# Transformer layer with mLSTM and differential attention branches and gated feed-forward

A Trainium2 kernel in raw Bass, and a series of changes to it. Each change is traced through the code, then its result is given.

Weights stream through a ring of four slots; the Scalar engine rounds each unit into `w_hi`, the Vector engine subtracts to get `w_lo`, and the Tensor engine sums three products per tile so that the result stays close to fp32. The mixing stage runs four turns of 64 units; eight units form one column chunk, and chunks alternate between `ps` banks 0 and 1 and banks 2 and 3, while scores and head values use banks 4 to 7. In each turn `qT` and `kT` first hold part of the attention projections and later the convolved queries and keys of the recurrent branch. The later stages gate and add the branches, project them, and run a gated feed-forward layer. Each engine runs its own program, and counting semaphores such as `hi_done`, `lo_done`, `pe_done`, `read_act`, `qk_lo` and `qk_ready` order them.

## The inputs

The reference program's inputs, by name, type and shape:

~~~text
x: float32 [1, 256, 2048]
g_pre_mix: float32 [1, 2048]
w_in: float32 [1, 2048, 18448]
b_gates: float32 [1, 16]
m_conv_w: float32 [1, 4, 4096]
m_conv_b: float32 [1, 4096]
m_head_norm: float32 [1, 2048]
lambda_q1: float32 [1, 128]
lambda_k1: float32 [1, 128]
lambda_q2: float32 [1, 128]
lambda_k2: float32 [1, 128]
a_head_norm: float32 [1, 2048]
w_branch_m: float32 [1, 2048, 2048]
w_branch_a: float32 [1, 2048, 2048]
w_out: float32 [1, 2048, 2048]
g_post_mix: float32 [1, 2048]
g_pre_ffn: float32 [1, 2048]
w_up: float32 [1, 2048, 11264]
ffn_conv_w: float32 [1, 3, 11264]
ffn_conv_b: float32 [1, 11264]
w_down: float32 [1, 5632, 2048]
g_post_ffn: float32 [1, 2048]
~~~

## The kernel

This version passes the check below. Parts that the changes do not touch are left out, as marked.

~~~python
from contextlib import ExitStack
import numpy as np
import concourse.bass as bass
from concourse import mybir
F32 = mybir.dt.float32
F32R = mybir.dt.float32r
ALU = mybir.AluOpType
ACT = mybir.ActivationFunctionType
AX_X = mybir.AxisListType.X
ds = bass.ds
P = 128
T = 256
TB = T // P
D = 2048
KT = D // P
HEADS = 8
HD = D // HEADS
QKD = 128
DFF = 5632
FT = DFF // P
CHUNK = 64
V_PITCH = HD + 4
AT_TWO, AT_ONE, AT_LAST, AT_ALL = V_PITCH, P + 4, 2 * V_PITCH, 2 * V_PITCH + 2 * (P + 4)
EPS = 1e-6
LAM_INIT = 0.2
SCALE_A = float(QKD) ** -0.5
M_Q, M_K, M_V, M_O = 0, D, 2 * D, 3 * D
M_IF = 4 * D
A_Q = M_IF + 2 * HEADS
A_K, A_V, G_M, G_A = A_Q + D, A_Q + 2 * D, A_Q + 3 * D, A_Q + 4 * D
RING = 4
UNIT = 1024
PITCH = UNIT + 32
LOOKAHEAD = 3
UNITS_CHUNK = KT // 2
TURNS_MIX, U_MIX = 4, 8 * UNITS_CHUNK
TURNS_BR, U_BR = 4, 3 * UNITS_CHUNK
TURNS_OUT, U_OUT = KT // 4, 8
TURNS_UP, U_UP = DFF // 512, 2 * UNITS_CHUNK
TURNS_DOWN, U_DOWN = FT // 4, 8
BASE_MIX = 0
BASE_BR = BASE_MIX + TURNS_MIX * U_MIX
BASE_OUT = BASE_BR + TURNS_BR * U_BR
BASE_UP = BASE_OUT + TURNS_OUT * U_OUT
BASE_DOWN = BASE_UP + TURNS_UP * U_UP
UNITS = BASE_DOWN + TURNS_DOWN * U_DOWN
def away(u):
    return u % RING * PITCH
def level_h(u):
    return u % RING * PITCH + (-16 if u % 2 else 16)
def level_ks(u):
    return u % RING * PITCH + (0 if u % 2 else 32)
def home_mix(u):
    return level_h(u) if u % U_MIX // UNITS_CHUNK in (2, 5) else away(u)
C_GPM, C_GMH, C_GAH, C_GPF = 0, 16, 32, 48
C_GB = 64
C_MCW, C_MCB = 65, 193
C_FCW, C_FCB = 225, 489
C_ALL = 577
C_WITH_GATES = C_ALL + KT * 2 * HEADS
C_EARLY = 128
F_ROW, LO_ROW = 32, 64
X_MS, X_RS, S_MS, S_RS = 0, 6, 8, 13
HALF = D // 2
PIECES = ((0, 0, HALF), (0, HALF, HALF), (1, 0, HALF), (1, HALF, HALF // 2), (1, HALF + HALF // 2, HALF // 2))
PIECES_EARLY = (0, 1, 3)
ROW_PIECES = ((0, 0, HALF), (0, HALF, HALF)) + tuple((1, c, HALF // 2) for c in range(0, D, HALF // 2))
QUARTER = D // 4
PIECES_OF = [[i for i, p in enumerate(PIECES) if p[0] == b] for b in range(TB)]
ROW_PIECES_OF = [[i for i, p in enumerate(ROW_PIECES) if p[0] == b] for b in range(TB)]
S_ID, S_ALIBI, S_TRI, S_SLOPE, S_ALL = 0, 128, 512, 640, 648
# ... lines 72 to 93 left out
def build_layer(nc, x, w_in, w_branch_m, w_branch_a, w_out, g_post_mix, w_up, w_down, g_post_ffn,
# ... lines 95 to 105 left out
    rows_dram = nc.dram_tensor("rows_dram", [3, HEADS, T], F32, kind="Internal").ap()
    ctx = ExitStack()
    with ctx:
        def sb(name, shape, dt=F32, stack=ctx):
            return stack.enter_context(nc.sbuf_tensor(name, shape, dt))
        def sem(name):
            return ctx.enter_context(nc.semaphore(name))
# ... lines 113 to 133 left out
        sb("v_shift", [P, 16], stack=heads)
        v_lo = sb("v_lo", [P, TB, 2, V_PITCH], F32R, stack=heads)
        og = sb("og", [P, 4, T], stack=heads)
        neg_g = sb("neg_g", [P, HEADS, T], stack=heads)
        prob = sb("prob", [P, 4, 384], stack=heads)
        at_hi = sb("at_hi", [P, AT_ALL], F32R, stack=heads)
        sb("on_shift", [P, 16], stack=heads)
        with ExitStack() as under_on:
            at_lo = sb("at_lo", [P, AT_ALL], F32R, stack=under_on)
        with ExitStack() as under_on:
            m_k0 = sb("m_k0", [P, 2, 4, P], F32R, stack=under_on)
        on = sb("on", [P, TB, 2, HD], stack=heads)
        um = sb("um", [P, 2, TB, HEADS], stack=heads)
        lam = sb("lam", [P, 4], stack=heads)
        ss = sb("ss", [P, 16], stack=heads)
        mx = sb("mx", [P, 2, 2, 2], stack=heads)
        sm = sb("sm", [P, 2, 2, 2], stack=heads)
        den2 = sb("den2", [P, 2, 2], stack=heads)
        floor2 = sb("floor2", [P, 2, 2], stack=heads)
        heads.close()
# ... lines 154 to 169 left out
        ps = ctx.enter_context(nc.psum_tensor("ps", [P, 8, 512], F32))
# ... lines 171 to 202 left out
        lam_dots = sem("lam_dots")
        lam_exp = sem("lam_exp")
        lam_ready = sem("lam_ready")
        read_act = sem("read_act")
        read_dve = sem("read_dve")
        conv_bias = sem("conv_bias")
        conv_sum = sem("conv_sum")
        conv_tanh = sem("conv_tanh")
        qk_ready = sem("qk_ready")
        qk_lo = sem("qk_lo")
        mq_hi = sem("mq_hi")
        mk_hi = sem("mk_hi")
        m_lo = sem("m_lo")
        v_lo_done = sem("v_lo_done")
        a_score = sem("a_score")
        a_max = sem("a_max")
        a_exp = sem("a_exp")
        a_prob = sem("a_prob")
        a_probT = sem("a_probT")
        a_probT_sb = sem("a_probT_sb")
        a_at_lo = sem("a_at_lo")
        a_num = sem("a_num")
# ... lines 225 to 270 left out
        def tile_bank(k):
            return 7 if k == 0 else (2, 3, 4, 5, 6, 2, 3, 4)[k // 2]
        def two_blocks(at):
            return at[:, 0:2 * AT_TWO].rearrange("p (j c) -> p j c", j=2)[:, :, 0:2 * P]
        def last_block(at):
            return at[:, AT_LAST:AT_ALL].rearrange("p (j c) -> p j c", j=2)[:, :, 0:P]
        def block(at, j, part):
            c = AT_LAST + j * AT_ONE if part == 2 else j * AT_TWO + part * P
            return at[:, c:c + P]
# ... lines 280 to 288 left out
        def ends_group(k):
            return k == 0 or k % 2 == 1
        def begins_group(k):
            return k == 1 or k % 2 == 0
        def groups_with(count, k):
            return count // KT * 9 + (k + 1 if k < 2 else k // 2 + 2)
        def piece(tensor, i):
            b, c0, n = PIECES[i]
            return tensor[:, b, c0:c0 + n]
        def row_piece(tensor, i, pieces=ROW_PIECES):
            b, c0, n = pieces[i]
            return tensor[:, b, c0:c0 + n]
        def ps_piece(i):
            b, c0, n = PIECES[i]
            return ps[:, 4 * b + c0 // 512:4 * b + (c0 + n) // 512, :].rearrange("p b c -> p (b c)")
        def rows_place(u, by_halves):
            return (u % 4, u // 4) if by_halves else (u // 2, u % 2)
        def last_split(u):
            if u < RING:
                return w_hi[:, level_ks(u):level_ks(u) + UNIT], w_lo[:, level_ks(u):level_ks(u) + UNIT]
            return h_units[0][:, u % RING, :], h_units[1][:, u % RING, :]
# ... lines 310 to 315 left out
        def units_done(n):
            return n + 1 + RING
        @program.sync
        def _(sp):
            def load(n, slot, dst_src):
                sp.wait_ge(raw_free, n + 1)
                dst, src = dst_src
                sp.dma_start(dst, src).then_inc(raw_loaded[slot], 16)
            def chunk_unit(u, view, col):
                k = 2 * (u % UNITS_CHUNK)
                return raw[:, u % RING, :].rearrange("p (k c) -> p k c", k=2), view[:, k:k + 2, ds(col, 512)]
# ... lines 327 to 373 left out
        def _(pool):
            steps = [0]
            def then(ins):
                steps[0] += 1
                ins.then_inc(pool_step, 1)
                pool.wait_ge(pool_step, steps[0])
            def root(out_ap, in_ap, eps):
                n = out_ap.shape[1]
                nc.gpsimd.tensor_tensor(out_ap, in_ap, terms[:, eps, 0:n], ALU.add)
                pool.drain()
                return nc.gpsimd.tensor_tensor(out_ap, out_ap, terms[:, 0, 0:n], ALU.pow)
# ... lines 385 to 391 left out
            PADS = 128
# ... lines 393 to 396 left out
            def inverse_root(b, column, ready, count, out_column, done):
                pool.wait_ge(ready, count)
                nc.gpsimd.tensor_tensor(stat[:, out_column + b:out_column + b + 1], stat[:, column:column + 1],
                                        terms[:, 0, 0:1], ALU.pow).then_inc(done, 1)
# ... lines 401 to 448 left out
        def _(scalar):
            def copy(out_ap, in_ap, scale=1.0):
                return nc.scalar.activation(out_ap, in_ap, ACT.Copy, scale=scale)
            def split(n4, n, slot, at):
                scalar.wait_ge(raw_loaded[slot], n4 * 16 + 16)
                scalar.wait_ge(pe_done, n + 1)
                copy(w_hi[:, at:at + UNIT], raw[:, slot, :]).then_inc(hi_done, 1)
            def split_ahead(turn, per_turn, base, u, home):
                u += LOOKAHEAD
                split(turn * (per_turn // RING) + (base + u) // RING, turn * per_turn + (base + u), u % RING, home(u))
            def banks(lo, n, k):
                return ps[:, lo:lo + n, :].rearrange("p b (t c) -> p (b t) c", c=k)
            def norm_tiles(count, gain, between):
# ... lines 462 to 470 left out
            def split_first(c, done):
                if c:
                    scalar.wait_ge(raw_loaded[0], 16)
                at = away(0) + c
                copy(w_hi[:, at:at + 512], raw[:, 0, c:c + 512]).then_inc(done, 1)
            def squares(src, i, place, scratch, column, done):
                b, c0, n = place
                nc.scalar.activation(scratch[:, b * D + c0:b * D + c0 + n], src, ACT.Square, scale=float(D) ** -0.5,
                                     accum_out=stat[:, column + i:column + i + 1]).then_inc(done, 1)
# ... lines 480 to 488 left out
            copy(hm_hi[:, :, 0:HEADS], wif_raw[:, :, 0:HEADS])
            copy(hm_hi[:, :, F_ROW:F_ROW + HEADS], wif_raw[:, :, HEADS:]).then_inc(wif_h, 1)
            scalar.wait_ge(first_loaded, 16)
            scalar.wait_ge(pe_done, 1)
# ... lines 493 to 506 left out
            def gate_exponents():
                scalar.wait_ge(gates_sb, 1)
                nc.scalar.activation(gate_log, fT, ACT.Abs)
                scalar.drain()
                nc.scalar.activation(gate_log, gate_log, ACT.Exp, scale=-1.0)
                scalar.wait_ge(lam_dots, 1)
                nc.scalar.activation(lam[:, 0:2], lam[:, 0:2], ACT.Exp).then_inc(lam_exp, 1)
                scalar.drain()
                nc.scalar.activation(gate_log, gate_log, ACT.Ln, bias=1.0).then_inc(gates_log, 1)
                scalar.wait_ge(chan_loaded, 32)
                scalar.wait_ge(chan_ready, 1)
            def conv_terms(g, c, pair, dst, tiles):
                for t in tiles:
                    tile = g * 4 + (t + (KT if c == 4 else 0))
# ... lines 521 to 524 left out
            def mix_turn(g, first):
                for u in range(U_MIX):
                    if u or not first:
                        split_ahead(g, U_MIX, BASE_MIX, u, home_mix)
                    if first and u == 3:
                        gate_rows()
                    if first and u == 5:
                        gate_exponents()
                    if u == 7:
                        scalar.wait_ge(pe_done, g * U_MIX + units_done(u))
                        copy(qT[:, :, 0:P], banks(0, 2, T)[:, :, 0:P])
                        copy(hm_hi[:, ds(g * 4, 4), 0:P], banks(0, 2, T)[:, :, P:T]).then_inc(read_act, 1)
                    if u == 15:
                        scalar.wait_ge(pe_done, g * U_MIX + units_done(u))
                        copy(kT[:, :, 0:P], banks(2, 2, T)[:, :, 0:P])
                        copy(ha_hi[:, ds(g * 4, 4), :], banks(2, 2, T)).then_inc(read_act, 1)
                    if u == 23:
                        scalar.wait_ge(pe_done, g * U_MIX + units_done(u))
                        copy(v_hi[:, :, :, 0:HD], ps[:, 0:2, :].rearrange("p b (j c) -> p b j c", j=2)).then_inc(read_act, 1)
                    if u in (20, 22):
                        j = (u - 20) // 2
                        scalar.wait_ge(a_max, g * 2 + (j + 1))
                        for m in range(2):
                            for blk, (c0, c1) in enumerate(((0, 128), (128, 384))):
                                ins = nc.scalar.activation(prob[:, 2 * j + m, c0:c1], prob[:, 2 * j + m, c0:c1], ACT.Exp,
# ... lines 550 to 552 left out
                    if u == 25:
                        scalar.wait_ge(a_probT, g + 1)
                        copy(two_blocks(at_hi), ps[:, 4:6, 0:2 * P])
                        copy(last_block(at_hi), ps[:, 4:6, 2 * P:3 * P]).then_inc(a_probT_sb, 1)
                    if u == 28:
                        scalar.wait_ge(a_num, g + 1)
                        for j in range(2):
                            for b in range(TB):
                                ins = nc.scalar.activation(on[:, b, j, :], ps[:, 6 + j, b * HD:b * HD + HD], ACT.Square,
                                                           scale=float(HD) ** -0.5, accum_out=ss[:, 2 * j + b:2 * j + b + 1])
                        ins.then_inc(a_ss, 1)
                    if u == 36:
                        scalar.wait_ge(qk_ready, g * 2 + 1)
                        copy(lam[:, 3:4], qT[:, 0, 0:1])
                        copy(hm_hi[:, ds(g * 4, 4), :], qT[:]).then_inc(mq_hi, 1)
                    if u == 44:
                        scalar.wait_ge(qk_ready, g * 2 + 2)
                        copy(m_k0[:, 0, :, :], kT[:, :, 0:P]).then_inc(mk_hi, 1)
                    if u == 37:
                        scalar.wait_ge(a_onT, g + 1)
                        for t in range(4):
                            ins = nc.scalar.activation(ha_hi[:, ds(g * 4 + t, 1), :],
                                                       ps[:, 4 + t // 2:5 + t // 2, t % 2 * T:t % 2 * T + T], ACT.Copy,
                                                       scale=chan[:, ds(g * 4 + (C_GAH + t), 1)])
                        ins.then_inc(a_hi, 1)
                    if u in (31, 32, 39, 40):
                        c = 3 if u < 35 else 4
# ... lines 580 to 596 left out
                    if u == 47:
                        scalar.wait_ge(pe_done, g * U_MIX + units_done(u))
                        copy(v_hi[:, :, :, 0:HD], ps[:, 2:4, :].rearrange("p b (j c) -> p b j c", j=2)).then_inc(read_act, 1)
                    if u == 48:
                        scalar.wait_ge(m_at, g + 1)
                        copy(two_blocks(at_hi), prob[:, 2:4, 0:2 * P])
                        copy(last_block(at_hi), prob[:, 2:4, 2 * P:3 * P]).then_inc(m_at_hi, 1)
                    if u == 52:
                        scalar.wait_ge(m_num, g + 1)
# ... lines 606 to 612 left out
                    if u == 55:
                        scalar.wait_ge(pe_done, g * U_MIX + units_done(u))
                        nc.scalar.activation(og[:], banks(0, 2, T), ACT.Tanh, scale=0.5).then_inc(read_act, 1)
                    if u == 59:
                        scalar.wait_ge(m_gated, g + 2)
# ... lines 618 to 622 left out
                    if u == 63:
                        scalar.wait_ge(pe_done, g * U_MIX + units_done(u))
                        nc.scalar.activation(gm[:, ds(g * 4, 4), :], banks(2, 2, T), ACT.Tanh, scale=0.5).then_inc(read_act, 1)
            mix_turn(0, True)
            with scalar.Fori(1, TURNS_MIX) as g:
                mix_turn(g, False)
            def first_tiles(src, scale, ready):
                scalar.wait_ge(*ready)
                for k in range(RING):
                    copy(ks_hi[:, k:k + 1, :], src[:, k:k + 1, :], scale=scale).then_inc(ks_h, 1)
            def branch_turn(g, last):
                for u in range(U_BR):
                    split_ahead(g, U_BR, BASE_BR, u, away)
                    if u == 7:
                        scalar.wait_ge(pe_done, g * U_BR + units_done(BASE_BR + u))
                        scalar.wait_ge(y_ready, g + 1)
                        nc.scalar.activation(ga[:], banks(4, 2, T), ACT.Tanh, scale=0.5).then_inc(ga_read, 1)
                    if last and u == 11:
                        first_tiles(y, 0.5, (y_ready, 2))
# ... lines 642 to 644 left out
            def split_last(first_unit, u):
                n = first_unit + u
                scalar.wait_ge(raw_loaded[u % RING], n // RING * 16 + 16)
                if u < RING:
                    scalar.wait_ge(pe_done, n + 1)
                copy(last_split(u)[0], raw[:, u % RING, :]).then_inc(hi_done, 1)
            def rows_phase(turns, per_turn, base, src, scale, src_ready, then_load, rest=None):
                if rest:
                    rest()
                def turn(g, first, last):
                    for u in range(per_turn):
# ... lines 656 to 663 left out
                        if k:
                            copy(ks_hi[:, k % RING:k % RING + 1, :], src[:, ds(g * 4 + k, 1), :], scale=scale).then_inc(ks_h, 1)
                turn(0, True, False)
                with scalar.Fori(1, turns - 1) as g:
                    turn(g, False, False)
                turn(turns - 1, False, True)
            def load_residual():
                scalar.dma_start(x1[:], x_v).then_inc(xres_loaded, 16)
                scalar.dma_start(gpost[:, 0, :], g_post_mix[0].partition_broadcast(P)).then_inc(gpost_loaded, 16)
# ... lines 673 to 681 left out
            def residual_squares(i):
                scalar.wait_ge(x1_ready, i + 1)
                squares(row_piece(x1, i), i, ROW_PIECES[i], act_flat[:, TB * D:], X_MS, x_ms)
            def first_up_split(u):
                scalar.wait_ge(raw_loaded[u], BASE_UP // RING * 16 + 16)
                copy(w_hi[:, away(u):away(u) + UNIT], raw[:, u, :]).then_inc(hi_done, 1)
            output_squares(0, 0)
            output_squares(1, 0)
# ... lines 690 to 699 left out
            norm_tiles(KT, C_GPF, {10: lambda: first_up_split(3)})
            def up_terms(g, first_tile, pair, dst):
                for t in range(4):
                    tile = g * 4 + (first_tile + t)
# ... lines 704 to 707 left out
            def value_terms(g):
                scalar.wait_ge(pe_done, g * U_UP + units_done(BASE_UP + U_UP - 1))
                up_terms(g, FT, 1, gate[:, 4:8, :])
# ... lines 711 to 733 left out
            def load_gain():
                scalar.dma_start(gpost[:, 0, :], g_post_ffn[0].partition_broadcast(P)).then_inc(gpost_loaded, 16)
# ... lines 736 to 740 left out
        def _(vec):
            def stt(out_ap, in0, scalar, in1, op0, op1):
                return nc.vector.scalar_tensor_tensor(out=out_ap, in0=in0, scalar=scalar, in1=in1, op0=op0, op1=op1)
            def split(n, slot, at):
                vec.wait_ge(hi_done, n + 1)
                nc.vector.tensor_tensor(w_lo[:, at:at + UNIT], raw[:, slot, :],
                                        w_hi[:, at:at + UNIT].bitcast(F32), ALU.subtract).then_inc(lo_done, 1)
            def split_ahead(turn, per_turn, base, u, home):
                u += LOOKAHEAD
                split(turn * per_turn + (base + u), u % RING, home(u))
            def norm_tiles(count, gain, between):
                for k in range(KT):
# ... lines 753 to 756 left out
                    stt(h_lo[:, k, :], ps[:, tile_bank(k), k % 2 * T:k % 2 * T + T], chan[:, gain + k:gain + k + 1],
                        h_hi[:, k, :].bitcast(F32), ALU.mult, ALU.subtract).then_inc(h_done, 1)
            nc.vector.sem_inc(raw_free, RING)
            for starts_at_one in (m_gated, y_ready, bm_read, ba_read, gate_read, val_read, act_ready):
                nc.vector.sem_inc(starts_at_one, 1)
            def partial_sum(pieces, column, ready, before, j):
                first = stat[:, column + pieces[0]:column + pieces[0] + 1]
                vec.wait_ge(ready, before + pieces[j] + 1)
                nc.vector.tensor_scalar(first, first, stat[:, column + pieces[j]:column + pieces[j] + 1], None, ALU.add)
                vec.drain()
            def full_sum(pieces, column, ready, before, done):
                first = stat[:, column + pieces[0]:column + pieces[0] + 1]
                i = pieces[-1]
                vec.wait_ge(ready, before + i + 1)
                nc.vector.tensor_scalar(first, first, stat[:, column + i:column + i + 1], EPS, ALU.add, ALU.add).then_inc(done, 1)
            def mean_square(pieces, column, ready, before, done):
                for j in range(1, len(pieces) - 1):
                    partial_sum(pieces, column, ready, before, j)
                full_sum(pieces, column, ready, before, done)
            def normed(b, dst, src, count, columns):
                vec.wait_ge(x_rs, count + b + 1)
                for c0, c1 in columns:
                    nc.vector.tensor_scalar(dst[:, b, c0:c1], src[:, b, c0:c1], stat[:, X_RS + b:X_RS + b + 1], None,
                                            ALU.mult).then_inc(xn_ready[b], 1)
# ... lines 781 to 791 left out
            def split_first(c, hi, lo):
                at = away(0) + c
                vec.wait_ge(hi, 1)
                nc.vector.tensor_tensor(w_lo[:, at:at + 512], raw[:, 0, c:c + 512], w_hi[:, at:at + 512].bitcast(F32),
                                        ALU.subtract).then_inc(lo, 1)
            def split_second_half():
                normed(1, gm_rows, gm_rows, 0, (Q1,))
                split_first(512, hi_done, lo_done)
                wif_parts()
            def split_one():
                split(1, 1, away(1))
                normed(0, gm_rows, gm_rows, 0, (Q2,))
                normed(1, gm_rows, gm_rows, 0, (Q2,))
            def split_two():
                split(2, 2, away(2))
                normed(0, gm_rows, gm_rows, 0, (Q3,))
                normed(1, gm_rows, gm_rows, 0, (Q3,))
# ... lines 809 to 817 left out
            def gate_sums():
                vec.wait_ge(gates_lo, 1)
                nc.vector.tensor_tensor(iT, ps[0:HEADS, 7, 0:T], iT, ALU.add)
                nc.vector.tensor_tensor(fT, ps[F_ROW:F_ROW + HEADS, 7, 0:T], f_lo, ALU.add).then_inc(gates_sb, 1)
            lams = on[:].rearrange("p a b c -> p (a b c)")
            def lambda_dots():
                nc.vector.tensor_scalar(chan[:, C_GMH:C_GMH + KT], chan[:, C_GMH:C_GMH + KT], 0.5, None, ALU.mult)
                nc.vector.tensor_scalar(chan[:, C_GAH:C_GAH + KT], chan[:, C_GAH:C_GAH + KT], 1.0 - LAM_INIT, None,
                                        ALU.mult).then_inc(chan_ready, 1)
                vec.wait_ge(lam_loaded, 16)
                nc.vector.tensor_tensor(lams[:, 512:768], lams[:, 0:256], lams[:, 256:512], ALU.mult)
                vec.drain()
                nc.vector.reduce_sum(lam[:, 0:2], lams[:, 512:768].rearrange("p (a c) -> p a c", a=2), AX_X).then_inc(lam_dots, 1)
            def lambda_full():
                vec.wait_ge(lam_exp, 1)
                stt(lam[:, 2:3], lam[:, 1:2], -LAM_INIT, lam[:, 0:1], ALU.add, ALU.subtract)
                vec.wait_ge(chan_loaded, 32)
                vec.wait_ge(tables_loaded, 16)
            alibi = shp[:, S_ALIBI:S_ALIBI + 384].unsqueeze(1).broadcast_to([P, 2, 384])
            tri = shp[:, S_TRI:S_TRI + P].unsqueeze(1).broadcast_to([P, 2, P])
            flat = prob[:].rearrange("p a b -> p (a b)")
            def tiles_of(pair):
                return ps[:, 2 * pair:2 * pair + 2, :].rearrange("p b (t c) -> p (b t) c", c=T)
            def conv_taps(g, c, pair, dst, tiles, taps, first_tile, weight, stride):
                for j in range(1, taps):
                    for t in tiles:
                        tile = g * 4 + (first_tile + t)
                        off = t % 2 * T
                        ins = stt(dst[:, t, j:], ps[:, 2 * pair + t // 2, off:off + T - j],
                                  chan[:, ds(tile + (weight + (taps - 1 - j) * stride), 1)], dst[:, t, j:], ALU.mult, ALU.add)
                    if j < taps - 1:
                        vec.drain()
                return ins
            def mix_turn(g, first):
                for u in range(U_MIX):
                    if u or not first:
                        split_ahead(g, U_MIX, BASE_MIX, u, home_mix)
                    if first and u == 3:
                        gate_sums()
                    if first and u == 4:
                        lambda_dots()
                    if first and u == 7:
                        lambda_full()
                    if u == 8:
                        vec.wait_ge(read_act, g * 6 + 3)
                        nc.vector.tensor_tensor(hm_lo[:, ds(g * 4, 4), 0:P], tiles_of(0)[:, :, P:T],
                                                hm_hi[:, ds(g * 4, 4), 0:P].bitcast(F32), ALU.subtract).then_inc(qk_lo, 1)
                    if u == 15:
                        vec.wait_ge(read_act, g * 6 + 4)
                        nc.vector.tensor_tensor(ha_lo[:, ds(g * 4, 4), :], tiles_of(1),
                                                ha_hi[:, ds(g * 4, 4), :].bitcast(F32), ALU.subtract).then_inc(qk_lo, 1)
                    if u == 37:
                        vec.wait_ge(mq_hi, g + 1)
                        nc.vector.tensor_tensor(hm_lo[:, ds(g * 4, 4), :], qT[:], hm_hi[:, ds(g * 4, 4), :].bitcast(F32),
                                                ALU.subtract).then_inc(m_lo, 1)
                    if u == 45:
                        vec.wait_ge(mk_hi, g + 1)
                        nc.vector.tensor_tensor(m_k0[:, 1, :, :], kT[:, :, 0:P], m_k0[:, 0, :, :].bitcast(F32),
                                                ALU.subtract).then_inc(m_lo, 1)
                    if u in (18, 20):
                        j = (u - 18) // 2
                        vec.wait_ge(a_score, g * 2 + (j + 1))
                        stt(prob[:, 2 * j:2 * j + 2, :], alibi, shp[:, ds(g * 2 + (S_SLOPE + j), 1)],
                            ps[:, 4 + 2 * j:6 + 2 * j, 0:384], ALU.mult, ALU.add)
                        vec.drain()
                        nc.vector.reduce_max(mx[:, j, 0, :], prob[:, 2 * j:2 * j + 2, 0:128], AX_X)
                        nc.vector.reduce_max(mx[:, j, 1, :], prob[:, 2 * j:2 * j + 2, 128:384], AX_X)
                        vec.drain()
# ... lines 886 to 899 left out
                    if u in (24, 48):
                        vec.wait_ge(read_act, g * 6 + (5 if u == 24 else 6))
                        rows = ps[:, 0:2, :] if u == 24 else ps[:, 2:4, :]
                        nc.vector.tensor_tensor(v_lo[:, :, :, 0:HD], rows.rearrange("p b (j c) -> p b j c", j=2),
                                                v_hi[:, :, :, 0:HD].bitcast(F32), ALU.subtract).then_inc(v_lo_done, 1)
                    if u == 26:
                        vec.wait_ge(a_probT_sb, g + 1)
                        nc.vector.tensor_tensor(two_blocks(at_lo), ps[:, 4:6, 0:2 * P], two_blocks(at_hi).bitcast(F32), ALU.subtract)
                        nc.vector.tensor_tensor(last_block(at_lo), ps[:, 4:6, 2 * P:3 * P], last_block(at_hi).bitcast(F32),
                                                ALU.subtract).then_inc(a_at_lo, 1)
                    if u == 49:
                        vec.wait_ge(m_at_hi, g + 1)
                        nc.vector.tensor_tensor(two_blocks(at_lo), prob[:, 2:4, 0:2 * P], two_blocks(at_hi).bitcast(F32), ALU.subtract)
                        nc.vector.tensor_tensor(last_block(at_lo), prob[:, 2:4, 2 * P:3 * P], last_block(at_hi).bitcast(F32),
                                                ALU.subtract).then_inc(m_at_lo, 1)
                    if u == 29:
                        vec.wait_ge(a_rs, g + 1)
# ... lines 917 to 928 left out
                    if u in (31, 33, 39, 41):
# ... lines 930 to 934 left out
                        if t0 == 2:
                            vec.drain().then_inc(read_dve, 1)
                    if u in (35, 44):
                        dst = (qT if u == 35 else kT)[:].rearrange("p t c -> p (t c)")
                        vec.wait_ge(conv_tanh, g * 2 + (1 if u == 35 else 2))
                        stt(dst, flat[:, 0:4 * T], 1.0, dst, ALU.add, ALU.mult).then_inc(qk_ready, 1)
                    if u == 44:
                        vec.drain()
# ... lines 943 to 966 left out
                    if u == 59:
                        vec.wait_ge(m_onT, g + 1)
                        vec.wait_ge(read_act, g * 6 + 7)
                        stt(flat[:, 0:4 * T].rearrange("p (a b) -> p a b", a=2), og[:].rearrange("p (a t) c -> p a (t c)", a=2),
                            1.0, ps[:, 4:6, :], ALU.add, ALU.mult).then_inc(m_gated, 1)
# ... lines 972 to 981 left out
            def halves(ap):
                return ap.rearrange("p (a t) c -> p a (t c)", a=2)
# ... lines 984 to 989 left out
            def tile_rest(src, scale, k, slot, count):
                vec.wait_ge(ks_h, count)
                stt(ks_lo[:, slot:slot + 1, :], src[:, k, :], scale, ks_hi[:, slot:slot + 1, :].bitcast(F32),
                    ALU.mult, ALU.subtract).then_inc(ks_done, 1)
            def first_tiles(src, scale, tiles_before):
                for k in range(RING):
                    tile_rest(src, scale, slice(k, k + 1), k, tiles_before + k + 1)
            def branch_turn(g, last):
                for u in range(U_BR):
# ... lines 999 to 1001 left out
                    if u == 15:
                        vec.wait_ge(pe_done, g * U_BR + units_done(BASE_BR + u))
                        vec.wait_ge(read_act, 6 * TURNS_MIX + 2)
                        stt(halves(y[:, ds(g * 4, 4), :]), halves(gm[:, ds(g * 4, 4), :]), 1.0, ps[:, 0:2, :],
                            ALU.add, ALU.mult).then_inc(bm_read, 1)
# ... lines 1007 to 1011 left out
            def split_last(first_unit, u):
                vec.wait_ge(hi_done, first_unit + u + 1)
                hi, lo = last_split(u)
                nc.vector.tensor_tensor(lo, raw[:, u % RING, :], hi.bitcast(F32), ALU.subtract).then_inc(lo_done, 1)
            def rows_phase(turns, per_turn, base, src, scale, tiles_before, rest, late_rest=None):
                rest()
# ... lines 1018 to 1033 left out
            def gain_piece(i, phase):
                b, c0, n = PIECES[i]
                vec.wait_ge(ms_piece, phase * len(PIECES) + i + 1)
                nc.vector.tensor_tensor(piece(xn, i), ps_piece(i), gpost[:, 0, c0:c0 + n], ALU.mult).then_inc(gained, 1)
# ... lines 1038 to 1064 left out
            def third_quarters():
                normed(0, xn, x1, TB, (Q2,))
                normed(1, xn, x1, TB, (Q2,))
            def second_split():
                split(BASE_UP + 1, 1, away(1))
                normed(0, xn, x1, TB, (Q3,))
                normed(1, xn, x1, TB, (Q3,))
            norm_tiles(KT, C_GPF, {2: third_quarters, 4: second_split,
                                   6: lambda: split(BASE_UP + 2, 2, away(2)), 8: lambda: split(BASE_UP + 3, 3, away(3))})
            def value_head(g):
                vec.wait_ge(up_bias, g * 4 + 3)
                conv_taps(g, 1, 1, gate[:, 4:8, :], (0, 1), 3, FT, C_FCW, 88)
# ... lines 1077 to 1117 left out
        def _(pe):
            def three(out_ap, stat_hi, stat_lo, mov_hi, mov_lo, start, stop):
                nc.tensor.matmul(out_ap, stat_hi, mov_hi, start=start, stop=False, skip_group_check=True)
                nc.tensor.matmul(out_ap, stat_hi, mov_lo, start=False, stop=False, skip_group_check=True)
                return nc.tensor.matmul(out_ap, stat_lo, mov_hi, start=False, stop=stop, skip_group_check=True)
            def ready(n):
                pe.wait_ge(lo_done, n + 1 + RING)
            def unit_channels(u, pair, a_hi_t, a_lo_t, rows=range(2)):
                for kk in rows:
                    k = 2 * (u % UNITS_CHUNK) + kk
                    for t in range(4):
                        c = away(u) + kk * 512 + t * P
                        last = three(ps[:, 2 * pair + t // 2, t % 2 * T:t % 2 * T + T],
                                     w_hi[:, c:c + P], w_lo[:, c:c + P], a_hi_t[:, k, :], a_lo_t[:, k, :],
                                     start=k == 0 and t % 2 == 0, stop=k == KT - 1)
                if 1 in rows:
                    last.then_inc(pe_done, 1)
            def unit_tokens(u, pair):
                for kk in range(2):
                    k = 2 * (u % UNITS_CHUNK) + kk
# ... lines 1138 to 1143 left out
            EARLY, FIRST = 10, 8
# ... lines 1145 to 1153 left out
            def again(src, times, tiles):
                for i in range(times):
                    k = 1 + i % (tiles - 1)
                    nc.tensor.transpose(ps[:, tile_bank(k), k % 2 * T:k % 2 * T + P], src[:, 0, k * P:(k + 1) * P], ident)
# ... lines 1158 to 1179 left out
            def heads_out():
                for t in range(4):
                    for b in range(TB):
                        last = nc.tensor.transpose(ps[:, 4 + t // 2, t % 2 * T + b * P:t % 2 * T + (b + 1) * P],
                                                   on[:, b, t // 2, t % 2 * P:(t % 2 + 1) * P], ident)
                return last
# ... lines 1186 to 1194 left out
            GATE_TILES = {1: range(4), 2: range(4, 8), 3: range(8, KT)}
# ... lines 1196 to 1200 left out
            for g in range(TURNS_MIX):
                for u in range(U_MIX):
                    c = u // UNITS_CHUNK
                    if u % UNITS_CHUNK == 0:
                        if c in (4, 7):
                            pe.wait_ge(v_lo_done, g * 2 + (1 if c == 4 else 2))
                        if c in (5, 6):
                            pe.wait_ge(read_dve, g * 2 + (c - 4))
                        else:
                            pe.wait_ge(read_act, g * 6 + (c + 1 if c < 5 else 6))
                        if c in (2, 3):
                            pe.wait_ge(qk_lo, g * 2 + (c - 1))
                    if g == 0 and u in GATE_TILES:
                        if u == 1:
                            pe.wait_ge(wif_ready, 1)
                        for k in GATE_TILES[u]:
                            last = gate_tile(k)
                        if k == KT - 1:
                            last.then_inc(gates_psum, 1)
                    if g == 0 and u == 0:
                        pe.wait_ge(first_lo, 1)
# ... lines 1222 to 1235 left out
                    if g == 0 and u == 2:
                        tiles_before(gm_rows, 0, 2)
                    ready(g * U_MIX + (BASE_MIX + u))
                    if c in (2, 5):
                        unit_tokens(u, c % 2)
                    else:
                        unit_channels(u, c % 2, h_hi, h_lo)
                    if u == 17:
                        pe.wait_ge(read_act, g * 6 + 4)
                        pe.wait_ge(qk_lo, g * 2 + 2)
                        pe.wait_ge(m_gated, g + 1)
                        pe.wait_ge(gates_sb, 1)
                        for j in range(2):
                            for m in range(2):
                                q, k = qT[:, 2 * j + m, :], kT[:, 2 * j + m, :]
                                t = 4 * g + 2 * j + m
                                bank = 4 + 2 * j + m
                                three(ps[:, bank, P:P + T], hm_hi[:, t, 0:P], hm_lo[:, t, 0:P], ha_hi[:, t, :], ha_lo[:, t, :],
                                      start=True, stop=True)
                                last = nc.tensor.matmul(ps[:, bank, 0:P], q[:, 0:P], k[:, 0:P], start=True, stop=True)
                            last.then_inc(a_score, 1)
                    if u == 24:
                        pe.wait_ge(a_prob, g * 2 + 2)
                        for j in range(2):
                            for b in range(3):
                                last = nc.tensor.transpose(ps[:, 4 + j, b * P:(b + 1) * P], prob[:, 2 * j, b * P:(b + 1) * P], ident)
                        last.then_inc(a_probT, 1)
                    if u == 27:
                        pe.wait_ge(a_at_lo, g + 1)
                        pe.wait_ge(v_lo_done, g * 2 + 1)
                        for j in range(2):
                            last = head_values(j, lambda b: ps[:, 6 + j, b * HD:(b + 1) * HD])
                        last.then_inc(a_num, 1)
                    if u == 34:
                        pe.wait_ge(a_on, g + 1)
                        heads_out().then_inc(a_onT, 1)
                    if u == 46:
                        pe.wait_ge(qk_ready, g * 2 + 2)
                        pe.wait_ge(m_lo, g * 2 + 2)
                        pe.wait_ge(a_done, g + 1)
                        for j in range(2):
                            for dt in range(2):
                                t = 2 * j + dt
                                three(ps[:, 4 + j, 0:T], m_k0[:, 0, t, :], m_k0[:, 1, t, :], hm_hi[:, 4 * g + t, :],
                                      hm_lo[:, 4 * g + t, :], start=dt == 0, stop=dt == 1)
                            for dt in range(2):
                                last = nc.tensor.matmul(ps[:, 4 + j, T:T + P], kT[:, 2 * j + dt, P:T], qT[:, 2 * j + dt, P:T],
                                                        start=dt == 0, stop=dt == 1)
                        last.then_inc(m_score, 1)
                    if u == 51:
                        pe.wait_ge(m_at_lo, g + 1)
                        pe.wait_ge(v_lo_done, g * 2 + 2)
                        for j in range(2):
                            last = head_values(j, lambda b: ps[:, 4 + 2 * j + b, 0:HD + 2])
                        last.then_inc(m_num, 1)
                    if u == 58:
                        pe.wait_ge(m_on, g + 1)
                        heads_out().then_inc(m_onT, 1)
            with pe.Fori(0, TURNS_BR) as g:
                for u in range(U_BR):
# ... lines 1296 to 1299 left out
                    if u == 8:
                        pe.wait_ge(bm_read, g + 1)
                        pe.wait_ge(read_act, 6 * TURNS_MIX + 1)
                        pe.wait_ge(m_done, TURNS_MIX)
                    if u == 16:
                        pe.wait_ge(ba_read, g + 1)
                        pe.wait_ge(read_act, 6 * TURNS_MIX + 2)
                        pe.wait_ge(a_done, TURNS_MIX)
                    ready(g * U_BR + (BASE_BR + u))
                    unit_channels(u, (2, 0, 1)[c], *((h_hi, h_lo), (hm_hi, hm_lo), (ha_hi, ha_lo))[c])
            def rows_unit(u, b, first, last, banks=range(2)):
                kslot, half = rows_place(u, first or last)
                at = away(u) if first and u < LOOKAHEAD else level_ks(u)
# ... lines 1313 to 1324 left out
            def rows_phase(turns, per_turn, base, tiles_before, bank_waits):
# ... lines 1326 to 1341 left out
                for i, (b, c0, n) in enumerate(PIECES):
                    banks = range(c0 % HALF // 512, (c0 % HALF + n) // 512)
                    for u in range(c0 // HALF * RING, (c0 // HALF + 1) * RING):
                        if b == 0:
                            waits(turns - 1, u, False, True)
                        ins = rows_unit(u, b, False, True, banks)
                        if i not in PIECES_EARLY:
# ... lines 1349 to 1386 left out
            def down_banks(half):
                pe.wait_ge(*((gate_read, 2 * TURNS_UP + 1) if half == 0 else (val_read, TURNS_UP + 1)))
            rows_phase(TURNS_DOWN, U_DOWN, BASE_DOWN, KT, down_banks)
_INS = ['x', 'w_in', 'w_branch_m', 'w_branch_a', 'w_out', 'g_post_mix', 'w_up', 'w_down', 'g_post_ffn']
def kernel(**inputs):
# ... lines 1392 to 1400 left out
    for name, a in laid.items():
        arrays[f"in_{name}"] = a
        args.append(nc.dram_tensor(f"in_{name}", a.shape, mybir.dt.from_np(a.dtype), kind="ExternalInput").ap())
    args.append(nc.dram_tensor("out", (1, T, D), F32, kind="ExternalOutput").ap())
# ... lines 1405 to 1408 left out
~~~

## The check

Each version is built for the chip and then run in the instruction-level simulator with its race detector on. The run must end, and the outputs must be finite and agree with the reference within bounds. A version can fail by a data race (a PSUM bank conflict among them), a semaphore race, a deadlock, NaN or inf, wrong values, a read of memory that it has not written, or a refusal by the build. The simulator fills memory that was never written with NaN and refuses most reads of bytes that still belong to an earlier tile.

## Change 1, to the kernel above

~~~diff
--- before.py
+++ after.py
@@ -1248,10 +1248,8 @@
                         for j in range(2):
                             for m in range(2):
                                 q, k = qT[:, 2 * j + m, :], kT[:, 2 * j + m, :]
-                                t = 4 * g + 2 * j + m
                                 bank = 4 + 2 * j + m
-                                three(ps[:, bank, P:P + T], hm_hi[:, t, 0:P], hm_lo[:, t, 0:P], ha_hi[:, t, :], ha_lo[:, t, :],
-                                      start=True, stop=True)
+                                nc.tensor.matmul(ps[:, bank, P:P + T], q[:, P:T], k[:, 0:T], start=True, stop=True)
                                 last = nc.tensor.matmul(ps[:, bank, 0:P], q[:, 0:P], k[:, 0:P], start=True, stop=True)
                             last.then_inc(a_score, 1)
                     if u == 24:
@@ -1271,16 +1269,13 @@
                         heads_out().then_inc(a_onT, 1)
                     if u == 46:
                         pe.wait_ge(qk_ready, g * 2 + 2)
-                        pe.wait_ge(m_lo, g * 2 + 2)
                         pe.wait_ge(a_done, g + 1)
                         for j in range(2):
-                            for dt in range(2):
-                                t = 2 * j + dt
-                                three(ps[:, 4 + j, 0:T], m_k0[:, 0, t, :], m_k0[:, 1, t, :], hm_hi[:, 4 * g + t, :],
-                                      hm_lo[:, 4 * g + t, :], start=dt == 0, stop=dt == 1)
-                            for dt in range(2):
-                                last = nc.tensor.matmul(ps[:, 4 + j, T:T + P], kT[:, 2 * j + dt, P:T], qT[:, 2 * j + dt, P:T],
-                                                        start=dt == 0, stop=dt == 1)
+                            for s in range(2):
+                                for dt in range(2):
+                                    last = nc.tensor.matmul(ps[:, 4 + j, (0, 256)[s]:(256, 384)[s]],
+                                                            kT[:, 2 * j + dt, s * P:(s + 1) * P], qT[:, 2 * j + dt, s * P:T],
+                                                            start=dt == 0, stop=dt == 1)
                         last.then_inc(m_score, 1)
                     if u == 51:
                         pe.wait_ge(m_at_lo, g + 1)
~~~

The change replaces the hi/lo `three` products of both score stages with single fp32 matmuls on `qT` and `kT`, and drops the wait on `m_lo`. Two things are to be checked: whether every column of `qT` and `kT` that the `u == 17` matmuls read holds this turn's projection by then, and whether reads and writes formerly ordered through `m_lo` stay ordered.

At `u == 7` the Scalar engine runs `copy(qT[:, :, 0:P], ...)`, which fills columns 0 to 127 of each 256-column tile; columns P:T of that projection go to `hm_hi`. At `u == 15` `kT` also receives only 0:P. The full-width Vector write `stt(dst, ...)` stands at `u == 35`, behind `vec.wait_ge(a_score, g * 2 + (j + 1))` at `u == 18`, and `a_score` is raised by the `u == 17` matmuls themselves. Scalar's convolution trips stand behind `scalar.wait_ge(a_probT, g + 1)` at `u == 25`, raised by the Tensor engine at its `u == 24`.

On turn 0 the first matmul, j = m = 0, therefore takes `q[:, P:T]` from 128 unwritten columns of `qT`. Its `k[:, 0:T]` reaches into the unwritten half of `kT` in the same instruction.

At `u == 46` the new matmuls read only `qT` and `kT`, both covered by `qk_ready` at `g * 2 + 2`. The Vector reads at `u == 37` and `u == 45` precede its `m_gated` increment at `u == 59`, which Scalar awaits before the next turn's copies. That place holds; the first reads unwritten memory.

Verdict: it reads memory that it has not written, or goes out of bounds.

Result: the version read memory that it had not written, or went out of bounds.

~~~text
RuntimeError: Attempt to read data for sbuf tensor qT (id: 20) accessed memory that's uninitialized
~~~

## Change 2, to the kernel above

~~~diff
--- before.py
+++ after.py
@@ -209,6 +209,7 @@
         conv_sum = sem("conv_sum")
         conv_tanh = sem("conv_tanh")
         qk_ready = sem("qk_ready")
+        qk_hi = sem("qk_hi")
         qk_lo = sem("qk_lo")
         mq_hi = sem("mq_hi")
         mk_hi = sem("mk_hi")
@@ -532,12 +533,12 @@
                         gate_exponents()
                     if u == 7:
                         scalar.wait_ge(pe_done, g * U_MIX + units_done(u))
-                        copy(qT[:, :, 0:P], banks(0, 2, T)[:, :, 0:P])
-                        copy(hm_hi[:, ds(g * 4, 4), 0:P], banks(0, 2, T)[:, :, P:T]).then_inc(read_act, 1)
+                        copy(hm_hi[:, ds(g * 4, 4), 0:P], banks(0, 2, T)[:, :, P:T]).then_inc(qk_hi, 1)
+                        copy(qT[:, :, 0:P], banks(0, 2, T)[:, :, 0:P]).then_inc(read_act, 1)
                     if u == 15:
                         scalar.wait_ge(pe_done, g * U_MIX + units_done(u))
-                        copy(kT[:, :, 0:P], banks(2, 2, T)[:, :, 0:P])
-                        copy(ha_hi[:, ds(g * 4, 4), :], banks(2, 2, T)).then_inc(read_act, 1)
+                        copy(ha_hi[:, ds(g * 4, 4), :], banks(2, 2, T)).then_inc(qk_hi, 1)
+                        copy(kT[:, :, 0:P], banks(2, 2, T)[:, :, 0:P]).then_inc(read_act, 1)
                     if u == 23:
                         scalar.wait_ge(pe_done, g * U_MIX + units_done(u))
                         copy(v_hi[:, :, :, 0:HD], ps[:, 0:2, :].rearrange("p b (j c) -> p b j c", j=2)).then_inc(read_act, 1)
@@ -563,7 +564,6 @@
                         ins.then_inc(a_ss, 1)
                     if u == 36:
                         scalar.wait_ge(qk_ready, g * 2 + 1)
-                        copy(lam[:, 3:4], qT[:, 0, 0:1])
                         copy(hm_hi[:, ds(g * 4, 4), :], qT[:]).then_inc(mq_hi, 1)
                     if u == 44:
                         scalar.wait_ge(qk_ready, g * 2 + 2)
@@ -859,11 +859,11 @@
                     if first and u == 7:
                         lambda_full()
                     if u == 8:
-                        vec.wait_ge(read_act, g * 6 + 3)
+                        vec.wait_ge(qk_hi, g * 2 + 1)
                         nc.vector.tensor_tensor(hm_lo[:, ds(g * 4, 4), 0:P], tiles_of(0)[:, :, P:T],
                                                 hm_hi[:, ds(g * 4, 4), 0:P].bitcast(F32), ALU.subtract).then_inc(qk_lo, 1)
                     if u == 15:
-                        vec.wait_ge(read_act, g * 6 + 4)
+                        vec.wait_ge(qk_hi, g * 2 + 2)
                         nc.vector.tensor_tensor(ha_lo[:, ds(g * 4, 4), :], tiles_of(1),
                                                 ha_hi[:, ds(g * 4, 4), :].bitcast(F32), ALU.subtract).then_inc(qk_lo, 1)
                     if u == 37:
~~~

The change reorders the Scalar copies at `u == 7` and `u == 15`, signals the first of each on `qk_hi` for the Vector subtractions, and deletes the one-column copy into `lam`. Two things are to be checked: whether the `hm_hi` copy at `u == 36` needs only `qk_ready` before reading `qT`, and whether the subtractions may read their `ps` banks while the second copies run.

`qk_ready` rises twice a turn, at the Vector `stt` of `u == 35` and of `u == 44`, so `g * 2 + 1` stands for this turn's write of all `4 * T` columns of `qT`. The deleted copy carried no increment, and the lambda values lie in `lam` columns 0 to 2. The `hm_hi` copy needs only `qk_ready`.

The Trainium skill's page "PSUM — Partial Sum Buffer" forbids two engines in one bank and quadrant at once, two reads included, and calls the Scalar queue strict FIFO. At Vector `u == 8`, `split_ahead` first waits for `hi_done` of unit 11, which Scalar raises in its own `u == 8`, after the `qT` copy. Banks 0 and 1 are quiet by then.

At `u == 15` the split is of unit 18, and Scalar makes it before that trip's copies. What remains is `qk_hi` at `g * 2 + 2`, raised by the `ha_hi` copy. The next instruction, `copy(kT[:, :, 0:P], ...)`, reads banks 2 and 3 on all 128 partitions while the subtraction reads `tiles_of(1)`, the same banks. No wait separates the two reads.

Verdict: it fails with a data race.

Result: the version failed with a data race.

~~~text
PsumBankConflict: PSUM bank conflict (core 0): DVE READ(ps) and the earlier Activation READ(ps) both use PSUM bank 2, partitions 0-31, and nothing orders them: the earlier instruction is Activation instruction #59 and engine DVE is only synchronized with Activation instructions through #58. Two engines may not access one 2048-byte PSUM bank within the same 32-partition quadrant at the same time, reads included and whether or not their bytes overlap (here partitions 0-127 on Activation and 0-127 on DVE): the bank is one single-ported RAM per partition and the hardware does not arbitrate. On trn2 the NEFF runs to completion and NRT reports TRAINIUM_NC_ERROR_TYPE_PSUM_COLLISION (NRT_EXEC_COMPLETED_WITH_ERR, code 1004), a colliding read can return corrupted data and a colliding Activation or DVE write is mostly dropped; measured for every pairing of a PE write, an Activation read or write and a DVE read or write in one block, clean across quadrants and across banks. Order the two with a semaphore wait, or put them on different banks. (neuron-cc's scheduler fences such pairs, in a pass concourse does not run; Tile serializes the accesses to each PSUM bank.)
[cut]
~~~

## Change 3, to the kernel above

~~~diff
--- before.py
+++ after.py
@@ -1208,8 +1208,6 @@
                             pe.wait_ge(read_dve, g * 2 + (c - 4))
                         else:
                             pe.wait_ge(read_act, g * 6 + (c + 1 if c < 5 else 6))
-                        if c in (2, 3):
-                            pe.wait_ge(qk_lo, g * 2 + (c - 1))
                     if g == 0 and u in GATE_TILES:
                         if u == 1:
                             pe.wait_ge(wif_ready, 1)
~~~

The change removes the Tensor engine's waits on `qk_lo` at the starts of column chunks 2 and 3. Two things are to be checked: whether another wait orders the `hm_lo` subtraction's read of `ps` banks 0 and 1 before chunk 2 overwrites them, and whether another orders the `ha_lo` subtraction's read of banks 2 and 3 before chunk 3 does.

The `hm_lo` subtraction reads banks 0 and 1 at Vector `u == 8`. The Tensor engine enters chunk 2 at `u == 16`, and before `unit_tokens(u, c % 2)` it runs `ready(g * U_MIX + (BASE_MIX + u))`, the wait for the Vector split of unit 16. With `LOOKAHEAD = 3` that split is made at Vector `u == 13`, five trips after the subtraction. The Trainium skill's page "PSUM — Partial Sum Buffer" states that the Vector queue is strict FIFO and that an engine's increment fires on completion, so this `lo_done` count implies that the subtraction has finished with the banks. Scalar's copies out of them stay covered by `read_act` at `g * 6 + 3`.

The `ha_lo` subtraction reads banks 2 and 3 at Vector `u == 15`, and chunk 3 overwrites them from `u == 24`. On its way the Tensor engine passes `u == 17`, where `pe.wait_ge(qk_lo, g * 2 + 2)` is kept. `qk_lo` gains two counts a turn, from the `hm_lo` and then the `ha_lo` subtraction, so that wait covers both. It also orders both writes before the score matmuls read them.

Verdict: it passes the check.

Result: the version passed the check.

## Change 4, to the kernel above

This one passes the check and is taken as given; a later change starts from it.

~~~diff
--- before.py
+++ after.py
@@ -209,6 +209,7 @@
         conv_sum = sem("conv_sum")
         conv_tanh = sem("conv_tanh")
         qk_ready = sem("qk_ready")
+        qk_hi = sem("qk_hi")
         qk_lo = sem("qk_lo")
         mq_hi = sem("mq_hi")
         mk_hi = sem("mk_hi")
@@ -563,7 +564,7 @@
                         ins.then_inc(a_ss, 1)
                     if u == 36:
                         scalar.wait_ge(qk_ready, g * 2 + 1)
-                        copy(lam[:, 3:4], qT[:, 0, 0:1])
+                        scalar.drain()
                         copy(hm_hi[:, ds(g * 4, 4), :], qT[:]).then_inc(mq_hi, 1)
                     if u == 44:
                         scalar.wait_ge(qk_ready, g * 2 + 2)
~~~

## Change 5, on top of change 4

~~~diff
--- before.py
+++ after.py
@@ -533,12 +533,12 @@
                         gate_exponents()
                     if u == 7:
                         scalar.wait_ge(pe_done, g * U_MIX + units_done(u))
-                        copy(qT[:, :, 0:P], banks(0, 2, T)[:, :, 0:P])
-                        copy(hm_hi[:, ds(g * 4, 4), 0:P], banks(0, 2, T)[:, :, P:T]).then_inc(read_act, 1)
+                        copy(hm_hi[:, ds(g * 4, 4), 0:P], banks(0, 2, T)[:, :, P:T]).then_inc(qk_hi, 1)
+                        copy(qT[:, :, 0:P], banks(0, 2, T)[:, :, 0:P]).then_inc(read_act, 1)
                     if u == 15:
                         scalar.wait_ge(pe_done, g * U_MIX + units_done(u))
-                        copy(kT[:, :, 0:P], banks(2, 2, T)[:, :, 0:P])
-                        copy(ha_hi[:, ds(g * 4, 4), :], banks(2, 2, T)).then_inc(read_act, 1)
+                        copy(ha_hi[:, ds(g * 4, 4), :], banks(2, 2, T)).then_inc(qk_hi, 1)
+                        copy(kT[:, :, 0:P], banks(2, 2, T)[:, :, 0:P]).then_inc(read_act, 1)
                     if u == 23:
                         scalar.wait_ge(pe_done, g * U_MIX + units_done(u))
                         copy(v_hi[:, :, :, 0:HD], ps[:, 0:2, :].rearrange("p b (j c) -> p b j c", j=2)).then_inc(read_act, 1)
@@ -564,7 +564,6 @@
                         ins.then_inc(a_ss, 1)
                     if u == 36:
                         scalar.wait_ge(qk_ready, g * 2 + 1)
-                        scalar.drain()
                         copy(hm_hi[:, ds(g * 4, 4), :], qT[:]).then_inc(mq_hi, 1)
                     if u == 44:
                         scalar.wait_ge(qk_ready, g * 2 + 2)
@@ -860,7 +859,7 @@
                     if first and u == 7:
                         lambda_full()
                     if u == 8:
-                        vec.wait_ge(read_act, g * 6 + 3)
+                        vec.wait_ge(qk_hi, g * 2 + 1)
                         nc.vector.tensor_tensor(hm_lo[:, ds(g * 4, 4), 0:P], tiles_of(0)[:, :, P:T],
                                                 hm_hi[:, ds(g * 4, 4), 0:P].bitcast(F32), ALU.subtract).then_inc(qk_lo, 1)
                     if u == 15:
~~~

The change reorders the Scalar copies at `u == 7` and `u == 15`, signals the first of each on `qk_hi`, moves the `u == 8` subtraction to that semaphore, and removes the drain at `u == 36`. Two things are to be checked: whether `qk_hi` at `g * 2 + 1` guarantees everything that subtraction reads, and whether the `hm_hi` copy at `u == 36` is ordered without the drain.

`qk_hi` gains two counts a turn, from the `hm_hi` copy at `u == 7` and the `ha_hi` copy at `u == 15`, so `g * 2 + 1` means this turn's `hm_hi` columns are written. Scalar had awaited `pe_done` before that copy, so the projection is in banks 0 and 1. The `qT` copy that follows also reads those banks, and `qk_hi` does not cover it. Vector `u == 8`, however, begins with `split_ahead` for unit 11 and its `vec.wait_ge(hi_done, n + 1)`. Scalar raises that count in its own `u == 8`, behind the `qT` copy; the Trainium skill's page "TensorE: Matmul & The Clock Gate" states that ACT is strict FIFO. Both copies are done before the subtraction reads the banks.

At `u == 15` Vector still awaits `read_act` at `g * 6 + 4`, now attached to the `kT` copy, the second of its pair. The Tensor engine's `read_act` waits likewise cover both copies.

At `u == 36` Scalar awaits `qk_ready` at `g * 2 + 1`, raised by the Vector `stt` of `u == 35` that writes the whole of `qT`. A drain would wait for Scalar's own work, while the value comes from Vector, so the semaphore alone gives the order.

Verdict: it passes the check.

Result: the version passed the check.

## Change 6, on top of change 3

~~~diff
--- before.py
+++ after.py
@@ -140,8 +140,6 @@
         sb("on_shift", [P, 16], stack=heads)
         with ExitStack() as under_on:
             at_lo = sb("at_lo", [P, AT_ALL], F32R, stack=under_on)
-        with ExitStack() as under_on:
-            m_k0 = sb("m_k0", [P, 2, 4, P], F32R, stack=under_on)
         on = sb("on", [P, TB, 2, HD], stack=heads)
         um = sb("um", [P, 2, TB, HEADS], stack=heads)
         lam = sb("lam", [P, 4], stack=heads)
@@ -209,10 +207,6 @@
         conv_sum = sem("conv_sum")
         conv_tanh = sem("conv_tanh")
         qk_ready = sem("qk_ready")
-        qk_lo = sem("qk_lo")
-        mq_hi = sem("mq_hi")
-        mk_hi = sem("mk_hi")
-        m_lo = sem("m_lo")
         v_lo_done = sem("v_lo_done")
         a_score = sem("a_score")
         a_max = sem("a_max")
@@ -561,13 +555,6 @@
                                 ins = nc.scalar.activation(on[:, b, j, :], ps[:, 6 + j, b * HD:b * HD + HD], ACT.Square,
                                                            scale=float(HD) ** -0.5, accum_out=ss[:, 2 * j + b:2 * j + b + 1])
                         ins.then_inc(a_ss, 1)
-                    if u == 36:
-                        scalar.wait_ge(qk_ready, g * 2 + 1)
-                        copy(lam[:, 3:4], qT[:, 0, 0:1])
-                        copy(hm_hi[:, ds(g * 4, 4), :], qT[:]).then_inc(mq_hi, 1)
-                    if u == 44:
-                        scalar.wait_ge(qk_ready, g * 2 + 2)
-                        copy(m_k0[:, 0, :, :], kT[:, :, 0:P]).then_inc(mk_hi, 1)
                     if u == 37:
                         scalar.wait_ge(a_onT, g + 1)
                         for t in range(4):
@@ -836,8 +823,6 @@
             alibi = shp[:, S_ALIBI:S_ALIBI + 384].unsqueeze(1).broadcast_to([P, 2, 384])
             tri = shp[:, S_TRI:S_TRI + P].unsqueeze(1).broadcast_to([P, 2, P])
             flat = prob[:].rearrange("p a b -> p (a b)")
-            def tiles_of(pair):
-                return ps[:, 2 * pair:2 * pair + 2, :].rearrange("p b (t c) -> p (b t) c", c=T)
             def conv_taps(g, c, pair, dst, tiles, taps, first_tile, weight, stride):
                 for j in range(1, taps):
                     for t in tiles:
@@ -858,22 +843,6 @@
                         lambda_dots()
                     if first and u == 7:
                         lambda_full()
-                    if u == 8:
-                        vec.wait_ge(read_act, g * 6 + 3)
-                        nc.vector.tensor_tensor(hm_lo[:, ds(g * 4, 4), 0:P], tiles_of(0)[:, :, P:T],
-                                                hm_hi[:, ds(g * 4, 4), 0:P].bitcast(F32), ALU.subtract).then_inc(qk_lo, 1)
-                    if u == 15:
-                        vec.wait_ge(read_act, g * 6 + 4)
-                        nc.vector.tensor_tensor(ha_lo[:, ds(g * 4, 4), :], tiles_of(1),
-                                                ha_hi[:, ds(g * 4, 4), :].bitcast(F32), ALU.subtract).then_inc(qk_lo, 1)
-                    if u == 37:
-                        vec.wait_ge(mq_hi, g + 1)
-                        nc.vector.tensor_tensor(hm_lo[:, ds(g * 4, 4), :], qT[:], hm_hi[:, ds(g * 4, 4), :].bitcast(F32),
-                                                ALU.subtract).then_inc(m_lo, 1)
-                    if u == 45:
-                        vec.wait_ge(mk_hi, g + 1)
-                        nc.vector.tensor_tensor(m_k0[:, 1, :, :], kT[:, :, 0:P], m_k0[:, 0, :, :].bitcast(F32),
-                                                ALU.subtract).then_inc(m_lo, 1)
                     if u in (18, 20):
                         j = (u - 18) // 2
                         vec.wait_ge(a_score, g * 2 + (j + 1))
@@ -1240,16 +1209,13 @@
                         unit_channels(u, c % 2, h_hi, h_lo)
                     if u == 17:
                         pe.wait_ge(read_act, g * 6 + 4)
-                        pe.wait_ge(qk_lo, g * 2 + 2)
                         pe.wait_ge(m_gated, g + 1)
                         pe.wait_ge(gates_sb, 1)
                         for j in range(2):
                             for m in range(2):
                                 q, k = qT[:, 2 * j + m, :], kT[:, 2 * j + m, :]
-                                t = 4 * g + 2 * j + m
                                 bank = 4 + 2 * j + m
-                                three(ps[:, bank, P:P + T], hm_hi[:, t, 0:P], hm_lo[:, t, 0:P], ha_hi[:, t, :], ha_lo[:, t, :],
-                                      start=True, stop=True)
+                                nc.tensor.matmul(ps[:, bank, P:P + T], q[:, P:T], k[:, 0:T], start=True, stop=True)
                                 last = nc.tensor.matmul(ps[:, bank, 0:P], q[:, 0:P], k[:, 0:P], start=True, stop=True)
                             last.then_inc(a_score, 1)
                     if u == 24:
@@ -1269,16 +1235,13 @@
                         heads_out().then_inc(a_onT, 1)
                     if u == 46:
                         pe.wait_ge(qk_ready, g * 2 + 2)
-                        pe.wait_ge(m_lo, g * 2 + 2)
                         pe.wait_ge(a_done, g + 1)
                         for j in range(2):
-                            for dt in range(2):
-                                t = 2 * j + dt
-                                three(ps[:, 4 + j, 0:T], m_k0[:, 0, t, :], m_k0[:, 1, t, :], hm_hi[:, 4 * g + t, :],
-                                      hm_lo[:, 4 * g + t, :], start=dt == 0, stop=dt == 1)
-                            for dt in range(2):
-                                last = nc.tensor.matmul(ps[:, 4 + j, T:T + P], kT[:, 2 * j + dt, P:T], qT[:, 2 * j + dt, P:T],
-                                                        start=dt == 0, stop=dt == 1)
+                            for s in range(2):
+                                for dt in range(2):
+                                    last = nc.tensor.matmul(ps[:, 4 + j, (0, 256)[s]:(256, 384)[s]],
+                                                            kT[:, 2 * j + dt, s * P:(s + 1) * P], qT[:, 2 * j + dt, s * P:T],
+                                                            start=dt == 0, stop=dt == 1)
                         last.then_inc(m_score, 1)
                     if u == 51:
                         pe.wait_ge(m_at_lo, g + 1)
~~~

The change deletes `m_k0`, the hi/lo splits of `qT` and `kT` with their semaphores, and computes both score stages with single fp32 matmuls. Two things are to be checked: whether nothing left relies on the ordering that `qk_lo` and `m_lo` gave, and whether all columns of `qT` and `kT` read at `u == 17` have been written with this turn's projections.

The deleted Vector subtractions at `u == 8` and `u == 15` were the users of banks 0 to 3 that `qk_lo` reported. Scalar's copies out of those banks remain, and the Tensor engine awaits them through `read_act`, at `g * 6 + 3` for chunk 2 and `g * 6 + 4` for chunk 3. At `u == 46` the new matmuls read `qT` and `kT` alone, and `qk_ready` at `g * 2 + 2` stands for both `stt` writes, at `u == 35` and `u == 44`. The removed ordering is not missed.

At `u == 7` the kept line `copy(qT[:, :, 0:P], ...)` fills 128 of the 256 columns of each tile, and columns P:T of the projection still go to `hm_hi`. `kT` gets 0:P at `u == 15`. The full-width `stt` at Vector `u == 35` lies behind that engine's `a_score` wait at `u == 18`, and Scalar's convolution trips lie behind `a_probT` at `u == 25`; the Tensor engine raises both only after issuing the j = 0 score matmuls.

On turn 0 the first matmul at `u == 17` thus loads `q[:, P:T]` from unwritten columns of `qT`. Its operand `k[:, 0:T]` includes the unwritten half of `kT`, in the same instruction.

Verdict: it reads memory that it has not written, or goes out of bounds.

Result: the version read memory that it had not written, or went out of bounds.

~~~text
RuntimeError: Attempt to read data for sbuf tensor qT (id: 20) accessed memory that's uninitialized
~~~
